# Two modulated attention layers, a gated recurrent mixer and routed experts

A Trainium2 kernel in Tile, and a series of changes to it. Each change is traced through the code, then its result is given.

The kernel runs two layers of grouped-query and latent attention over four blocks of 128 tokens, then a layer with gated attention and a linear recurrence, then an expert stage that picks rows by top-16 search. Gemm weights arrive by `Q.dma_start` into three `wf` slots, are split into `hi` and `lo` parts, and are multiplied by `T` into "g" banks, with three products per block. Apart from the first two groups of layer 0, which `ada_group` makes, the modulation rows `mod` are made by the generator `background` in steps of one weight tile each; `tick` draws steps inside the loops and `need` draws what is missing before a reader. The expert stage computes indices in `route`, gathers rows in `u_dots` on `G`, and builds the matrices `A0` and `A1` in `act_steps`. Tracked reads and writes of each tile order the engines, and each tag hands out its slots in the order in which the code first writes its tiles.

## The inputs

The reference program's inputs, by name, type and shape:

~~~text
x: float32 [1, 256, 2048]
c: float32 [1, 2048]
ctx: float32 [1, 256, 2048]
c_ctx: float32 [2048]
w_ada: float32 [2, 2048, 6144]
b_ada: float32 [2, 6144]
norm_g: float32 [2, 2048]
w_in: float32 [2, 2048, 4672]
q_gain: float32 [2, 128]
k_gain: float32 [2, 128]
cq_gain: float32 [2, 512]
ckv_gain: float32 [2, 512]
w_uq: float32 [2, 512, 1536]
w_ukv: float32 [2, 512, 2048]
w_out: float32 [2, 2048, 2048]
final_g: float32 [2048]
c_2: float32 [1, 2048]
w_ada_2: float32 [1, 2048, 12288]
b_ada_2: float32 [1, 12288]
g_mix_2: float32 [1, 2048]
w_in_2: float32 [1, 2048, 5128]
b_f_2: float32 [1, 8]
conv_w_2: float32 [1, 4, 1024]
conv_b_2: float32 [1, 1024]
lru_w_a_2: float32 [1, 8, 128, 128]
lru_b_a_2: float32 [1, 1024]
lru_w_x_2: float32 [1, 8, 128, 128]
lru_b_x_2: float32 [1, 1024]
lru_lambda_2: float32 [1, 1024]
g_attn_out_2: float32 [1, 1024]
g_lru_out_2: float32 [1, 1024]
w_out_2: float32 [1, 2048, 2048]
g_ffn_2: float32 [1, 2048]
peer_w_q_2: float32 [1, 2048, 2048]
peer_k1_2: float32 [1, 8, 128, 128]
peer_k2_2: float32 [1, 8, 128, 128]
peer_u_2: float32 [1, 16384, 2048]
peer_v_2: float32 [1, 16384, 2048]
g_final_2: float32 [2048]
~~~

## The kernel

This version passes the check below. Parts that the changes do not touch are left out, as marked.

~~~python
from contextlib import ExitStack
import concourse.bass as bass
import concourse.tile as tile
from concourse import mybir
from concourse._compat import with_exitstack
F32 = mybir.dt.float32
F32R = mybir.dt.float32r
U32 = mybir.dt.uint32
AF = mybir.ActivationFunctionType
OP = mybir.AluOpType
AX = mybir.AxisListType
PSUM = bass.MemoryType.PSUM
DRAM = bass.MemoryType.DRAM
D = 2048
NK = 16
EPS = 1e-6
NSLAB = 10
HP = 0
GT = (0.25, 0.6, 0.5)
AT = (2, 3, 0)
@with_exitstack
def body(ctx: ExitStack, tc: tile.TileContext, A, out, taps):
    nc = tc.nc
    V, S, G, T, Q = nc.vector, nc.scalar, nc.gpsimd, nc.tensor, nc.sync
    const = ctx.enter_context(tc.tile_pool(name="const", bufs=1))
    dram = ctx.enter_context(tc.tile_pool(name="dram", bufs=1, space=DRAM))
    small = ctx.enter_context(tc.tile_pool(name="small", bufs=4))
    keepp = ctx.enter_context(tc.tile_pool(name="keepp", bufs=4))
    left, right = ExitStack(), ExitStack()
    c1 = left.enter_context(tc.tile_pool(name="c1", bufs=1))
    wp = left.enter_context(tc.tile_pool(name="wp", bufs=1))
    tmp = left.enter_context(tc.tile_pool(name="tmp", bufs=3))
    slabp = right.enter_context(tc.tile_pool(name="slabp", bufs=NSLAB, side="right"))
    pp = ctx.enter_context(tc.tile_pool(name="pp", bufs=1, space=PSUM))
    def slab(name, dt=F32):
        return slabp.tile([128, 2048], dt, tag="slab", name=name)
    def keep(name, dt=F32):
        return keepp.tile([128, 2048], dt, tag="keep", name=name)
    def view(ap, a, **kw):
        return ap.rearrange(a, **kw)
    def t512(name="t512"):
        return tmp.tile([128, 512], F32, tag="t512", name=name, bufs=7)
    def bank(tag, name):
        return pp.tile([128, 512], F32, tag=tag, name=name, bufs={"g": 4, "m": 3, "a": 1}[tag])
    def tap(name, ap):
        if taps is not None and name in taps:
            Q.dma_start(taps[name], ap)
    def mm(o, l, r, start, stop):
        T.matmul(out=o, lhsT=l, rhs=r, start=start, stop=stop)
    ident = const.tile([128, 128], F32, name="ident")
    Q.dma_start(ident, A["k_ident"])
    ones = c1.tile([128, 128], F32, name="ones")
    V.memset(ones, 1.0)
    trile = c1.tile([128, 128], F32, name="trile")
    Q.dma_start(trile, A["k_trile"])
    trigt = c1.tile([128, 256], F32, name="trigt")
    V.memset(trigt, 1.0)
    Q.dma_start(trigt[:, 128:256], A["k_trigt"])
    cmask = c1.tile([128, 128], F32, name="cmask")
    Q.dma_start(cmask, A["k_cmask"])
    iota16 = c1.tile([128, 16], F32, name="iota16")
    Q.dma_start(iota16, A["k_iota16"])
    ropeA = c1.tile([128, 2, 2, 128], F32, name="ropeA")
    Q.dma_start(ropeA, A["k_ropeA"])
    ropeB = c1.tile([128, 2, 2, 64], F32, name="ropeB")
    Q.dma_start(ropeB, A["k_ropeB"])
    perm = c1.tile([128, 128], F32, name="perm")
    Q.dma_start(perm, A["k_perm"])
    ropeT = c1.tile([128, 2, 256], F32, name="ropeT")
    Q.dma_start(ropeT, A["k_ropeT"])
    mhalf = const.tile([128, 16], F32, name="mhalf")
    V.memset(mhalf, -0.5)
    def bcast(ap_row, n):
        return bass.AP(tensor=ap_row.tensor, offset=ap_row.offset, ap=[[0, 128], [1, n]])
    def rows16(ap_row, n=16):
        return ap_row.rearrange("(k p) -> k p", p=128)
    def rstd_of(ssq, n, k):
        V.tensor_scalar(ssq, ssq, 1.0 / n, EPS, OP.mult, OP.add)
        G.tensor_tensor(ssq, ssq, mhalf[:, 0:k], OP.pow)
    def split_w(w, eng=None):
        hi = wp.tile(list(w.shape), F32R, tag="wh", name="wh", bufs=2)
        lo = wp.tile(list(w.shape), F32R, tag="wl", name="wl", bufs=2)
        S.copy(hi, w)
        (eng or V).tensor_tensor(lo, w, hi.bitcast(F32), OP.subtract)
        return hi, lo
    def load_w(src):
        w = wp.tile(list(src.shape), F32, tag="wf", name="wf", bufs=3)
        Q.dma_start(w, src)
        return w
    cst = c1.tile([128, NK, 32], F32, name="cst")
    V.memset(cst, 0.0)
    crow = c1.tile([48, 128], F32, name="crow")
# ... lines 93 to 101 left out
    mod = [dram.tile([2, 6144], F32, name=f"mod{l}") for l in range(2)] + [dram.tile([1, 12288], F32, name="mod2")]
    def ada_group(l, g):
        for _ in ada_steps(l, g):
            pass
    def ada_steps(l, g):
        wsrc, bsrc = (A["w_ada"][l], A["b_ada"][l]) if l < 2 else (A["w_ada_2"][0], A["b_ada_2"][0])
        c0 = g * 2048
        bt = t512("adab")
        Q.dma_start(bt, bass.AP(tensor=bsrc.tensor, offset=bsrc.offset + c0, ap=[[512, 4], [0, 32], [1, 512]]))
        pa = bank("a", "pa")
        for k in range(NK):
            w = load_w(wsrc[k * 128:(k + 1) * 128, c0:c0 + 2048])
            for j in range(4):
                mm(pa[32 * j:32 * j + 32, :], cst[:, k, :], w[:, j * 512:(j + 1) * 512], k == 0, k == NK - 1)
            if k < NK - 1:
                yield
        ms = t512("adam")
        V.tensor_tensor(ms, pa, bt, OP.add)
        for i, m in enumerate((0, 1) if l < 2 else (2,)):
            S.dma_start(mod[l][i, c0:c0 + 2048].rearrange("(j c) -> j c", c=512),
                        view(ms, "(j m) c -> m j c", m=32)[m])
        yield
    def background():
        for l, gs in ((0, (2,)), (1, (0, 1, 2)), (2, (0, 1, 2, 4, 3, 5))):
            for g in gs:
                yield from ada_steps(l, g)
    bg = background()
    bg_n = [0]
    gt = [0]
    acc = [0.0]
    def tick(n=1):
        acc[0] += n
        while acc[0] >= 1:
            acc[0] -= 1
            if next(bg, 1) is None:
                bg_n[0] += 1
    def need(n):
        tick(max(0, n - bg_n[0]))
    def transposed_split(xn, tbs, hi, lo, scale_bias):
        n = len(tbs)
        for kt in range(NK):
            pt = bank("m", "pt")
            for i, tb in enumerate(tbs):
                T.transpose(pt[:, i * 128:(i + 1) * 128], xn[tb][:, kt * 128:(kt + 1) * 128], ident)
            h, lw = hi(kt), lo(kt)
            if scale_bias is None:
                S.copy(h, pt[:, 0:n * 128])
                V.tensor_tensor(lw, pt[:, 0:n * 128], h.bitcast(F32), OP.subtract)
            else:
                t = t512("ht")
                for a, b, sc, bi in scale_bias(kt):
                    S.activation(t[:, a:b], pt[:, a:b], AF.Identity, bias=bi, scale=sc)
                V.tensor_copy(h, t[:, 0:n * 128])
                V.tensor_tensor(lw, t[:, 0:n * 128], h.bitcast(F32), OP.subtract)
    class HT:
        def __init__(self, Tn, name):
            self.T = Tn
            self.per = 2048 // Tn
            n = NK // self.per
            self.h = [slab(f"{name}h{i}", F32R) for i in range(n)]
            self.l = [slab(f"{name}l{i}", F32R) for i in range(n)]
        def _v(self, s, kt, a, b):
            o = (kt % self.per) * self.T
            return s[kt // self.per][:, o + a:o + b]
        def hi(self, kt, a=0, b=None):
            return self._v(self.h, kt, a, self.T if b is None else b)
        def lo(self, kt, a=0, b=None):
            return self._v(self.l, kt, a, self.T if b is None else b)
    def mm3(o, ah, al, bh, bl, start, stop):
        mm(o, ah, bh, start, False)
        mm(o, ah, bl, False, False)
        mm(o, al, bh, False, stop)
    def gemm_nat(w2d, c0, n, ht, tbs, evac, nkt=NK):
        ps = {tb: bank("g", "pg") for tb in tbs}
        for kp in range(nkt // 4):
            w = load_w(w2d[kp * 512:(kp + 1) * 512, c0:c0 + n].rearrange("(k p) c -> p k c", p=128))
            tick(GT[gt[0]])
            for k2 in range(2):
                wh, wl = split_w(w[:, 2 * k2:2 * k2 + 2, :])
                for tb in tbs:
                    for k in range(2):
                        kt = kp * 4 + k2 * 2 + k
                        a = tb * 128
                        mm3(ps[tb][:, 0:n], ht.hi(kt, a, a + 128), ht.lo(kt, a, a + 128), wh[:, k, :], wl[:, k, :],
                            kt == 0, kt == nkt - 1)
        for tb in tbs:
            evac(tb, ps[tb][:, 0:n])
    def gemm_tr(w2d, c0, ht, a, b, evac, n=512, nkt=NK, eng=None):
        ps = [bank("g", "pg") for _ in range(n // 128)]
        for kp in range(nkt // 4):
            w = load_w(w2d[kp * 512:(kp + 1) * 512, c0:c0 + n].rearrange("(k p) c -> p k c", p=128))
            tick(GT[gt[0]])
            for k2 in range(2):
                wh, wl = split_w(w[:, 2 * k2:2 * k2 + 2, :], eng)
                for m in range(n // 128):
                    for k in range(2):
                        kt = kp * 4 + k2 * 2 + k
                        sl = slice(m * 128, (m + 1) * 128)
                        mm3(ps[m][:, 0:b - a], wh[:, k, sl], wl[:, k, sl], ht.hi(kt, a, b), ht.lo(kt, a, b),
                            kt == 0, kt == nkt - 1)
        for m in range(n // 128):
            evac(m, ps[m][:, 0:b - a])
    def softmax_rows(ps, n, scale):
        mx = small.tile([128, 2], F32, tag="mx", name="mx")
        V.reduce_max(mx[:, 0:1], ps[:, 0:n], axis=AX.X)
        V.tensor_scalar(mx[:, 0:1], mx[:, 0:1], -scale, None, OP.mult)
        p = t512("P")
        S.activation(p[:, 0:n], ps[:, 0:n], AF.Exp, bias=mx[:, 0:1], scale=scale, accum_out=mx[:, 1:2])
        V.reciprocal(mx[:, 1:2], mx[:, 1:2])
        V.tensor_scalar(p[:, 0:n], p[:, 0:n], mx[:, 1:2], None, OP.mult)
        return p
    def pt_blocks(p, nb, dst):
        pt = bank("m", "ppt")
        for i in range(nb):
            T.transpose(pt[:, i * 128:(i + 1) * 128], p[:, i * 128:(i + 1) * 128], ident)
        S.copy(dst, view(pt[:, 0:nb * 128], "s (b q) -> s b q", q=128))
    ga_row = {}
    xd = dram.tile([512, 2048], F32, name="xd")
    sgd = [dram.tile([128, NK, 512], F32, name=f"sgd{l}") for l in range(2)]
    gains = c1.tile([128, 2, 2, 128], F32, name="gains")
# ... lines 222 to 224 left out
    def load_mods(rows, name):
        r = tmp.tile([128, 128], F32, tag="modr", name="modr", bufs=2)
        for i, a in enumerate(rows):
            Q.dma_start(r[i * 16:(i + 1) * 16], a.rearrange("(k p) -> k p", p=128))
        n = 16 * len(rows)
        pt = bank("m", "pmod")
        T.transpose(pt[:, 0:n], r[0:n], ident[0:n, 0:n])
        m = c1.tile([128, len(rows), 16], F32, name=name)
        V.tensor_copy(m, pt[:, 0:n].rearrange("p (a b) -> p a b", b=16))
        return m
    def x_stats(x):
        q = small.tile([128, 1], F32, tag="ssq", name="ssq", bufs=8)
        j = slab("junk")
        S.activation(j, x, AF.Square, accum_out=q)
        return q
    xt = {}
    ssq = {}
    for tb in (2, 3, 0, 1):
        xt[tb] = keep(f"x{tb}")
        src = A["ctx"][0, tb * 128:(tb + 1) * 128] if tb < 2 else A["x"][0, (tb - 2) * 128:(tb - 1) * 128]
        S.dma_start(xt[tb], src)
        ssq[tb] = x_stats(xt[tb])
    for g in range(2):
        ada_group(0, g)
    for l in range(2):
        qtbs = (0, 1, 2, 3) if l == 0 else (2, 3)
        q0 = 0 if l == 0 else 256
        nq = 512 - q0
        w_in = A["w_in"][l]
        md = mod[l]
        gt[0] = l
        need(48 * l)
        m = load_mods([md[0, 0:2048], md[0, 2048:4096], md[1, 0:2048], md[1, 2048:4096], A["norm_g"][l]], f"m{l}")
        for i in (1, 3):
            V.scalar_tensor_tensor(m[:, i], m[:, i], 1.0, m[:, 4], OP.add, OP.mult)
        ht = HT(512, f"h{l}")
        xn = {}
        for tb in range(4):
            rstd_of(ssq[tb], D, 1)
            if l == 0:
                pass
            else:
                Q.dma_start(xd[tb * 128:(tb + 1) * 128, :], xt[tb])
            xn[tb] = xt[tb]
            V.tensor_scalar(xn[tb], xt[tb], ssq[tb], None, OP.mult)
        transposed_split(xn, range(4), ht.hi, ht.lo,
                         lambda kt: [(0, 256, m[:, 3, kt:kt + 1], m[:, 2, kt:kt + 1]),
                                     (256, 512, m[:, 1, kt:kt + 1], m[:, 0, kt:kt + 1])])
        def ev_g(h0):
            def f(mi, ps):
                t = t512("sg")
                S.activation(t[:, 0:nq], ps, AF.Silu)
                S.dma_start(sgd[l][:, h0 + mi, 0:nq], t[:, 0:nq])
            return f
        for c in range(2):
            gemm_tr(w_in, 1536 + c * 512, ht, q0, 512, ev_g(4 * c))
        for c in range(2):
            gemm_tr(w_in, 3648 + c * 512, ht, q0, 512, ev_g(8 + 4 * c))
        nats = [slab(f"nat{i}") for i in range(2)]
        krn = tmp.tile([128, 4, 64], F32, tag="krn", name="krn", bufs=1)
        def ev_nat(tb, ps, c0, n):
            o = (tb % 2) * 1024
            k = min(n, 1024 - c0)
            S.copy(nats[tb // 2][:, o + c0:o + c0 + k], ps[:, 0:k])
            if k < n:
                V.tensor_copy(krn[:, tb], ps[:, k:n])
        if l == 0:
            parts = [(0, 364, qtbs), (364, 362, qtbs), (726, 362, qtbs)]
        else:
            parts = [(0, 512, qtbs), (512, 288, (0, 1, 2, 3)), (800, 288, (0, 1, 2, 3))]
        for c0, n, tbs in parts:
            gemm_nat(w_in, 2560 + c0, n, ht, tbs, lambda tb, ps, c0=c0, n=n: ev_nat(tb, ps, c0, n))
        cqT = [keep(f"cqT{i}", F32R) for i in range(2)]
        ckT = [keep(f"ckT{i}", F32R) for i in range(2)]
        cg = [tmp.tile([128, 512], F32, tag="cg", name=f"cg{l}{i}", bufs=2) for i in range(2)]
        Q.dma_start(cg[0], bcast(A["cq_gain"][l], 512))
        Q.dma_start(cg[1], bcast(A["ckv_gain"][l], 512))
        krT = tmp.tile([128, 512], F32, tag="krT", name=f"krT{l}", bufs=1)
        def cview(t, tb):
            return t.rearrange("p (r t) -> p r t", r=4)[:, :, tb * 128:(tb + 1) * 128]
        for tb in range(4):
            for i, dst in ((0, cqT), (1, ckT)):
# ... lines 307 to 310 left out
                sq = small.tile([128, 1], F32, tag="ssq", name="ssq", bufs=8)
# ... lines 312 to 322 left out
            if tb < 2:
                V.tensor_copy(kr[:, 0:64], krn[:, tb])
            else:
                x = krn[:, tb]
                cc, ss = ropeB[:, tb - 2, 0], ropeB[:, tb - 2, 1]
# ... lines 328 to 337 left out
        kT = kv[:, 0:1024].rearrange("p (h t) -> p h t", h=2)
        vv = kv[:, 1024:2048].rearrange("p (b c) -> p b c", b=4)
        def head_norm_rope(ps, nh, gain, tb):
            n = nh * 128
            sq = t512("hsq")
            S.activation(sq[:, 0:n], ps, AF.Square)
            r = small.tile([128, 4], F32, tag="hr", name="hr", bufs=4)
# ... lines 345 to 355 left out
            def bc(a):
                return a.unsqueeze(1).to_broadcast([128, nh, a.shape[-1]])
            V.tensor_tensor(sv[:, :, 0:64], xv[:, :, 64:128], bc(ss[:, 0:64]), OP.mult)
            V.tensor_tensor(sv[:, :, 64:128], xv[:, :, 0:64], bc(ss[:, 64:128]), OP.mult)
# ... lines 360 to 362 left out
        def ev_kv(tb, ps):
            S.copy(vv[:, tb], ps[:, 256:512])
            x = head_norm_rope(ps[:, 0:256], 2, gains[:, l, 1], tb)
            pt = bank("m", "pkt")
            for h in range(2):
                T.transpose(pt[:, h * 128:(h + 1) * 128], x[:, h * 128:(h + 1) * 128], ident)
            S.copy(kT[:, :, tb * 128:(tb + 1) * 128], pt[:, 0:256].rearrange("p (h t) -> p h t", h=2))
        gemm_nat(w_in, 1024, 512, ht, range(4), ev_kv)
        def ev_q(i):
            def f(tb, ps):
                x = head_norm_rope(ps, 4, gains[:, l, 0], tb)
                pt = bank("m", "pqt")
                for h in range(4):
                    T.transpose(pt[:, h * 128:(h + 1) * 128], x[:, h * 128:(h + 1) * 128], ident)
                S.copy(qT[i].rearrange("p (h t) -> p h t", h=4)[:, :, tb * 128:(tb + 1) * 128],
                       pt.rearrange("p (h t) -> p h t", h=4))
            return f
        for i in range(2):
            gemm_nat(w_in, i * 512, 512, ht, qtbs, ev_q(i))
        yt = HT(512, f"y{l}")
        def emit_y(ps, h, nh, a, n):
            sg = t512("sgl")
            sgv = sg[:, 0:nh * n].rearrange("p (h t) -> p h t", h=nh)
            Q.dma_start(sgv, sgd[l][:, h:h + nh, a - q0:a - q0 + n])
            y = t512("y")
            V.tensor_tensor(y[:, 0:nh * n], ps[:, 0:nh * n], sg[:, 0:nh * n], OP.mult)
            yv = y[:, 0:nh * n].rearrange("p (h t) -> p h t", h=nh)
            dh = yt.h[h // 4].rearrange("p (k t) -> p k t", k=4)[:, h % 4:h % 4 + nh, a:a + n]
            dl = yt.l[h // 4].rearrange("p (k t) -> p k t", k=4)[:, h % 4:h % 4 + nh, a:a + n]
            S.copy(dh, yv)
            V.tensor_tensor(dl, yv, dh.bitcast(F32), OP.subtract)
        for kvh in range(2):
            for qb in qtbs:
                nb = 2 if qb < 2 else 4
                for h2 in range(2):
                    pts = tmp.tile([128, 4, 256], F32, tag="mpt", name="pts", bufs=2)
                    tick(AT[l])
                    for h in range(2):
                        ps = bank("g", "pS")
                        o = (h2 * 2 + h) * 512 + qb * 128
                        mm(ps[:, 0:nb * 128], qT[kvh][:, o:o + 128], kT[:, kvh, 0:nb * 128], True, True)
                        p = softmax_rows(ps, nb * 128, 128 ** -0.5)
                        pt_blocks(p, nb, pts[:, 0:nb, h * 128:(h + 1) * 128])
                    po = bank("m", "po")
                    for b in range(nb):
                        mm(po[:, 0:256], vv[:, b, kvh * 128:(kvh + 1) * 128], pts[:, b], b == 0, b == nb - 1)
                    emit_y(po, kvh * 4 + h2 * 2, 2, qb * 128, 128)
        w_uq, w_ukv = A["w_uq"][l], A["w_ukv"][l]
        def split_uq(w):
            hi = wp.tile([128, 2, 384], F32R, tag="wh", name="wh", bufs=2)
            lo = wp.tile([128, 2, 384], F32R, tag="wl", name="wl", bufs=2)
            wv = w.rearrange("p k (h c) -> p k h c", c=192)
            for a, b, c0, c1 in ((0, 256, 0, 128), (256, 384, 128, 192)):
                hv, lv = [t[:, :, a:b].rearrange("p k (h c) -> p k h c", h=2) for t in (hi, lo)]
                S.copy(hv, wv[:, :, :, c0:c1])
                V.tensor_tensor(lv, wv[:, :, :, c0:c1], hv.bitcast(F32), OP.subtract)
            return hi, lo
        def cs(t, r, a, b):
            return t[:, r * 512 + a:r * 512 + b]
        for hp in range(4):
# ... lines 423 to 455 left out
                    r4 = [t[:, kt % 2, :].rearrange("p (h c) -> p h c", c=256)[:, :, 128:256] for t in ws[kt // 2]]
                    mm3(pss[2 + tb // 2][:, (tb % 2) * 256:(tb % 2) * 256 + 256], cs(ckT[0], kt, a, a + 128),
                        cs(ckT[1], kt, a, a + 128), r4[0], r4[1], kt == 0, kt == 3)
            for i in range(2):
                S.copy(ks[:, i * 512:(i + 1) * 512], pss[i])
                V.tensor_copy(ks[:, 1024 + i * 512:1536 + i * 512], pss[2 + i])
            for i in range(2):
                h = hp * 2 + i
                rb = slice(64 * i, 64 * i + 64)
                for qp in sorted({qb // 2 for qb in qtbs}):
                    nb = 2 if qp == 0 else 4
                    tick(AT[l])
                    pts = tmp.tile([128, 4, 256], F32, tag="mpt", name="mpt", bufs=2)
                    for j in range(2):
                        a = (qp * 2 + j) * 128
                        ps = bank("g", "pS")
                        mm(ps[:, 0:nb * 128], qs[:, i * 512 + a:i * 512 + a + 128], ks[:, i * 512:i * 512 + nb * 128],
                           True, False)
                        mm(ps[:, 0:nb * 128], qs[rb, 1024 + a:1024 + a + 128], krT[rb, 0:nb * 128], False, True)
                        p = softmax_rows(ps, nb * 128, 192 ** -0.5)
                        pt_blocks(p, nb, pts[:, 0:nb, j * 128:(j + 1) * 128])
                    po = bank("m", "po")
                    for b in range(nb):
# ... lines 479 to 482 left out
        need(16 + 48 * l)
        for r in ((0, 1) if l == 0 else (0,)):
            gr[r] = slab(f"gr{r}")
            Q.dma_start(gr[r], bcast(md[r, 4096:6144], 2048))
        xo = {}
        ssqp = {}
        for tb in qtbs:
            xo[tb] = keep(f"xo{tb}")
            if l == 0:
                src = A["ctx"][0, tb * 128:(tb + 1) * 128] if tb < 2 else A["x"][0, (tb - 2) * 128:(tb - 1) * 128]
            else:
                src = xd[tb * 128:(tb + 1) * 128, :]
            Q.dma_start(xo[tb], src)
            ssqp[tb] = small.tile([128, 4], F32, tag="ssqp", name="ssqp", bufs=8)
        def ev_out(c):
            def f(tb, ps):
                s = slice(c * 512, (c + 1) * 512)
                t = t512("ro")
                V.tensor_tensor(t, ps, gr[1 if tb < 2 else 0][:, s], OP.mult)
                V.tensor_tensor(xo[tb][:, s], xo[tb][:, s], t, OP.add)
                S.activation(t, xo[tb][:, s], AF.Square, accum_out=ssqp[tb][:, c:c + 1])
            return f
        for c in range(4):
            gemm_nat(A["w_out"][l], c * 512, 512, yt, qtbs, ev_out(c))
        ssq = {}
        for tb in qtbs:
            ssq[tb] = small.tile([128, 1], F32, tag="ssq", name="ssq", bufs=8)
            V.tensor_reduce(ssq[tb], ssqp[tb], axis=AX.X, op=OP.add)
        xt = xo
        for tb in qtbs:
            tap(f"x{l}_{tb}", xt[tb])
    xt = {tb - 2: xt[tb] for tb in (2, 3)}
    ssq = {tb - 2: ssq[tb] for tb in (2, 3)}
    need(64 + 32)
    gt[0] = 2
    fg = slab("fg")
    Q.dma_start(fg, bcast(A["final_g"], 2048))
    m2d = mod[2]
    def m2row(i):
        return m2d[0, i * 2048:(i + 1) * 2048]
    m2 = load_mods([m2row(0), m2row(1), A["g_mix_2"][0]], "m2")
    V.scalar_tensor_tensor(m2[:, 1], m2[:, 1], 1.0, m2[:, 2], OP.add, OP.mult)
    xn = {}
    for tb in range(2):
        rstd_of(ssq[tb], D, 1)
        V.scalar_tensor_tensor(xt[tb], xt[tb], ssq[tb], fg, OP.mult, OP.mult)
# ... lines 529 to 531 left out
        V.tensor_scalar(xn[tb], xt[tb], q, None, OP.mult)
    ht = HT(256, "h2")
    transposed_split(xn, range(2), ht.hi, ht.lo, lambda kt: [(0, 256, m2[:, 1, kt:kt + 1], m2[:, 0, kt:kt + 1])])
    w_in = A["w_in_2"][0]
    pcr = c1.tile([80, 128], F32, name="pcr")
# ... lines 537 to 541 left out
    pch = c1.tile([128, 10, 8], F32, name="pch")
    V.tensor_copy(pch, pt[:, 0:80].rearrange("p (a b) -> p a b", b=8))
    bfr = c1.tile([128, 8], F32, name="bfr")
    Q.dma_start(bfr, bcast(A["b_f_2"][0], 8))
    def log1p_exp_neg_abs(dst, x, shape, name):
        z = small.tile(shape, F32, tag=name + "z", name=name + "z", bufs=1)
        s = small.tile(shape, F32, tag=name + "s", name=name + "s", bufs=1)
        s2 = small.tile(shape, F32, tag=name + "q", name=name + "q", bufs=1)
# ... lines 550 to 561 left out
    spl = c1.tile([128, 8], F32, name="spl")
    log1p_exp_neg_abs(spl, pch[:, 7], [128, 8], "lam")
    mneg = c1.tile([128, 8], F32, name="mneg")
    V.tensor_scalar(mneg, pch[:, 7], -1.0, 0.0, OP.mult, OP.max)
    V.tensor_tensor(spl, spl, mneg, OP.add)
    V.tensor_scalar(spl, spl, -8.0, None, OP.mult)
# ... lines 568 to 570 left out
    def ev_lx(n0):
        def f(mi, ps):
            n = n0 + mi
            lxp = t512("lxp")
            V.memset(lxp[:, 0:3], 0.0)
            S.copy(lxp[:, 3:259], ps)
            o = xc[:, n * 256:(n + 1) * 256]
            V.tensor_scalar(o, lxp[:, 0:256], pch[:, 0, n:n + 1], pch[:, 4, n:n + 1], OP.mult, OP.add)
            for i in range(1, 4):
                V.scalar_tensor_tensor(o, lxp[:, i:i + 256], pch[:, i, n:n + 1], o, OP.mult, OP.add)
        return f
    for c in range(2):
        gemm_tr(w_in, 3080 + c * 512, ht, 0, 256, ev_lx(4 * c))
    wa = wp.tile([128, 8, 128], F32, tag="wf", name="wf", bufs=3)
    Q.dma_start(wa, A["lru_w_a_2"][0].rearrange("n i j -> i n j"))
    wx = wp.tile([128, 8, 128], F32, tag="wf", name="wf", bufs=3)
# ... lines 587 to 608 left out
    def ev_ly(n0):
        def f(mi, ps):
            n = n0 + mi
            S.activation(ly[:, n * 256:(n + 1) * 256], ps, AF.Gelu_apprx_tanh)
        return f
    for c in range(2):
        gemm_tr(w_in, 4104 + c * 512, ht, 0, 256, ev_ly(4 * c))
    V.tensor_tensor(lgT, a2, ly, OP.mult)
    v2 = [slab(f"v2{tb}") for tb in range(2)]
    for c in range(3):
        gemm_nat(w_in, 2048 + c * 344, 344, ht, (0, 1),
                 lambda tb, ps, c=c: S.copy(v2[tb][:, c * 344:(c + 1) * 344], ps))
    lf = c1.tile([128, 2, 8], F32, name="lf")
    fx = c1.tile([128, 2, 8], F32, name="fx")
# ... lines 623 to 629 left out
    k2 = slab("k2")
    def ev_qk(dst, n0):
        def f(mi, ps):
            S.copy(dst[:, (n0 + mi) * 256:(n0 + mi + 1) * 256], ps)
        return f
    for dst, off in ((q2, 0), (k2, 1024)):
        for c in range(2):
            gemm_tr(w_in, off + c * 512, ht, 0, 256, ev_qk(dst, 4 * c))
    at2 = slab("at2")
    pn = bank("g", "pn")
    for h in range(8):
        tick(AT[2])
        pts = tmp.tile([128, 4, 256], F32, tag="mpt", name="mpt", bufs=2)
        for qb in range(2):
            nk = (qb + 1) * 128
            L = t512("L")[:, 0:256].rearrange("p (a b) -> p a b", b=128)
            V.tensor_scalar(L[:, qb], trile, lf[:, qb, h:h + 1], None, OP.mult)
            ps = bank("g", "pS")
            mm(ps[:, 0:nk], q2[:, h * 256 + qb * 128:h * 256 + qb * 128 + 128], k2[:, h * 256:h * 256 + nk], True, False)
            if qb == 0:
                mm(ps[:, 0:128], L[:, 0], trigt[:, 128:256], False, True)
            else:
                V.tensor_scalar(L[:, 0], ones, lf[:, 0, h:h + 1], None, OP.mult)
                mm(ps[:, 0:256], L[:, 1], trigt, False, False)
# ... lines 654 to 691 left out
    ssqp = [small.tile([128, 4], F32, tag="ssqp", name="ssqp", bufs=8) for _ in range(2)]
    def ev_out2(c):
        def f(tb, ps):
            s = slice(c * 512, (c + 1) * 512)
            t = t512("ro")
            V.tensor_tensor(t, ps, gr1[:, s], OP.mult)
            V.tensor_tensor(xt[tb][:, s], xt[tb][:, s], t, OP.add)
            S.activation(t, xt[tb][:, s], AF.Square, accum_out=ssqp[tb][:, c:c + 1])
        return f
# ... lines 701 to 713 left out
    for tb in range(2):
        q = small.tile([128, 1], F32, tag="ssq", name="ssq", bufs=8)
# ... lines 716 to 720 left out
        tap(f"h2f_{tb}", h2[tb])
    ht = HT(256, "h3")
    transposed_split(h2, range(2), ht.hi, ht.lo, None)
    kk = slab("kk")
    kkT = [kk[:, 0:1024], kk[:, 1024:2048]]
# ... lines 726 to 732 left out
    qpT = [slab("qpT0"), slab("qpT1")]
    def ev_qp(n0):
        def f(mi, ps):
            n = n0 + mi
            S.copy(qpT[n // 8][:, (n % 8) * 256:(n % 8 + 1) * 256], ps)
        return f
    eu = [const.tile([128, 128], U32, name=f"eu{tb}") for tb in range(2)]
    ei = [const.tile([128, 2, 128], F32, name=f"ei{tb}") for tb in range(2)]
    wr = [const.tile([128, 128], F32, name=f"wr{tb}") for tb in range(2)]
    dots = [const.tile([128, 128], F32, name=f"dots{tb}") for tb in range(2)]
    iota = const.tile([128, 128], F32, name="iota")
    Q.dma_start(iota, A["k_iota"])
    rtp = []
    def t256(name):
        return rtp[0].tile([128, 256], F32, tag="t256", name=name, bufs=5) if rtp else t512(name)[:, 0:256]
    def top16(src, n, vals, idx):
        rep = t256("rep")
        V.max(vals[:, 0:8], src)
        V.max_index(idx[:, 0:8], vals[:, 0:8], src)
        V.match_replace(rep[:, 0:n], vals[:, 0:8], src, -3.0e38)
        V.max(vals[:, 8:16], rep[:, 0:n])
        V.max_index(idx[:, 8:16], vals[:, 8:16], rep[:, 0:n])
    def route(tb, h):
        ps = bank("m", "psc")
        for j in range(2):
            n = 2 * h + j
            mm(ps[:, j * 128:(j + 1) * 128], qpT[n // 8][:, (n % 8) * 256 + tb * 128:(n % 8) * 256 + tb * 128 + 128],
               kkT[j][:, h * 128:(h + 1) * 128], True, True)
        sc = t256("sc")
        S.copy(sc, ps[:, 0:256])
        vv = small.tile([128, 48], F32, tag="tv", name="tv", bufs=2)
        ix = small.tile([128, 48], U32, tag="ti", name="ti", bufs=2)
        xf = small.tile([128, 64], F32, tag="tf", name="tf", bufs=2)
        top16(sc[:, 0:128], 128, vv[:, 0:16], ix[:, 0:16])
        top16(sc[:, 128:256], 128, vv[:, 16:32], ix[:, 16:32])
        cand = t256("cand").rearrange("p (a b) -> p a b", b=16)
        V.tensor_tensor(cand, vv[:, 0:16].unsqueeze(2).to_broadcast([128, 16, 16]),
                        vv[:, 16:32].unsqueeze(1).to_broadcast([128, 16, 16]), OP.add)
        top16(cand.rearrange("p a b -> p (a b)"), 256, vv[:, 32:48], ix[:, 32:48])
        V.tensor_copy(xf[:, 0:32], ix[:, 0:32])
        ab = small.tile([128, 32], U32, tag="tab", name="tab", bufs=2)
        V.tensor_scalar(ab[:, 0:16], ix[:, 32:48], 4, None, OP.logical_shift_right)
        V.tensor_scalar(ab[:, 16:32], ix[:, 32:48], 15, None, OP.bitwise_and)
        V.tensor_copy(xf[:, 32:64], ab)
        oh = t256("oh").rearrange("p (a b) -> p a b", b=16)
        hs = slice(h * 16, (h + 1) * 16)
        for j in range(2):
            V.tensor_tensor(oh, iota16.unsqueeze(1).to_broadcast([128, 16, 16]),
                            xf[:, 32 + 16 * j:48 + 16 * j].unsqueeze(2).to_broadcast([128, 16, 16]), OP.is_equal)
            V.tensor_tensor(oh, oh, xf[:, 16 * j:16 * j + 16].unsqueeze(1).to_broadcast([128, 16, 16]), OP.mult)
            V.tensor_reduce(ei[tb][:, j, hs], oh, axis=AX.X, op=OP.add)
        V.scalar_tensor_tensor(eu[tb][:, hs], ei[tb][:, 0, hs], 128.0, ei[tb][:, 1, hs], OP.mult, OP.add)
        nm = small.tile([128, 2], F32, tag="nm", name="nm", bufs=2)
        V.tensor_scalar(nm[:, 0:1], vv[:, 32:33], -1.0, None, OP.mult)
        S.activation(wr[tb][:, hs], vv[:, 32:48], AF.Exp, bias=nm[:, 0:1], accum_out=nm[:, 1:2])
        V.reciprocal(nm[:, 1:2], nm[:, 1:2])
        V.tensor_scalar(wr[tb][:, hs], wr[tb][:, hs], nm[:, 1:2], None, OP.mult)
    pu, pvv = A["peer_u_2"][0], A["peer_v_2"][0]
    def u_dots(tb, h):
        for i in range(h * 16, h * 16 + 16):
            t = slab("ug")
            with tc.high_priority(offset=HP):
                G.indirect_dma_start(out=t[:, :], out_offset=None, in_=pu,
                                     in_offset=bass.IndirectOffsetOnAxis(ap=eu[tb][:, i:i + 1], axis=0))
            V.tensor_tensor_reduce(t, t, h2[tb], 1.0, 0.0, OP.mult, OP.add, dots[tb][:, i:i + 1])
    for c in range(4):
        gemm_tr(A["peer_w_q_2"][0], c * 512, ht, 0, 256, ev_qp(4 * c))
        if c:
            u_dots(0, 2 * c - 2)
        with tc.high_priority(offset=HP):
            route(0, 2 * c)
        if c:
            u_dots(0, 2 * c - 1)
        with tc.high_priority(offset=HP):
            route(0, 2 * c + 1)
    left.close()
    left = ExitStack()
    a0p = left.enter_context(tc.tile_pool(name="a0p", bufs=1))
    ohp = left.enter_context(tc.tile_pool(name="ohp", bufs=4))
    rtp.append(left.enter_context(tc.tile_pool(name="rtp", bufs=2)))
    def act_steps(tb, pool, out, pool_share):
        S.activation(dots[tb], dots[tb], AF.Gelu_apprx_tanh)
        V.tensor_tensor(dots[tb], dots[tb], wr[tb], OP.mult)
        pt = bank("m" if tb else "g", "paT")
        for i, src in enumerate((dots[tb], ei[tb][:, 0], ei[tb][:, 1])):
            T.transpose(pt[:, i * 128:(i + 1) * 128], src, ident)
        aT = ohp.tile([128, 3, 128], F32, tag="aT", name="aT", bufs=2)
        V.tensor_copy(aT, pt[:, 0:384].rearrange("p (a b) -> p a b", a=3))
        out.append(pool.tile([128, 128, 128], F32, name=f"A{tb}"))
        yield
        for t0 in range(0, 128, 4):
            pA = bank("m" if tb else "g", "pA")
            o2 = ohp.tile([128, 4, 128], F32, tag="o2", name="o2", bufs=2)
            o1 = ohp.tile([128, 4, 128], F32, tag="o1", name="o1", bufs=2)
            if pool_share(t0 // 4):
                for t in range(4):
                    G.tensor_scalar(o2[:, t], iota, aT[:, 2, t0 + t:t0 + t + 1], None, OP.is_equal)
            else:
                V.tensor_tensor(o2, iota.unsqueeze(1).to_broadcast([128, 4, 128]),
                                aT[:, 2, t0:t0 + 4].unsqueeze(2).to_broadcast([128, 4, 128]), OP.is_equal)
            for t in range(4):
                V.tensor_scalar(o1[:, t], iota, aT[:, 1, t0 + t:t0 + t + 1], aT[:, 0, t0 + t:t0 + t + 1],
                                OP.is_equal, OP.mult)
                mm(pA[:, t * 128:(t + 1) * 128], o2[:, t], o1[:, t], True, True)
            S.copy(out[tb][:, :, t0:t0 + 4], pA.rearrange("p (t i) -> p i t", t=4))
            yield
    At = []
    a0 = act_steps(0, a0p, At, lambda i: True)
    u_dots(0, 6)
    with tc.high_priority(offset=HP):
        route(1, 0)
    u_dots(0, 7)
    next(a0)
    for h in range(8):
        if h < 7:
            with tc.high_priority(offset=HP):
                route(1, h + 1)
        u_dots(1, h)
        for _ in range(4):
            next(a0, None)
    right.close()
    right = ExitStack()
    a1p = right.enter_context(tc.tile_pool(name="a1p", bufs=1, side="right"))
    vp = right.enter_context(tc.tile_pool(name="vp", bufs=2, side="right"))
    y = {0: [bank("g", "y0") for _ in range(4)]}
    nacc = [0, 0]
    def v_chunk(c, tbs):
        vf = keep("vf")
        Q.dma_start(vf, pvv[c * 128:(c + 1) * 128, :])
        ah = ohp.tile([128, 256], F32R, tag="ah", name="ah", bufs=2)
        al = ohp.tile([128, 256], F32R, tag="al", name="al", bufs=2)
# ... lines 864 to 867 left out
        for j2 in range(2):
            vh = vp.tile([128, 1024], F32R, tag="vh", name="vh")
            vl = vp.tile([128, 1024], F32R, tag="vl", name="vl")
# ... lines 871 to 889 left out
    def finish(tb):
        q4 = small.tile([128, 4], F32, tag="ssqp", name="ssqp", bufs=8)
        for j in range(4):
            s = slice(j * 512, (j + 1) * 512)
            t = ohp.tile([128, 512], F32, tag="o2", name="ft", bufs=2)
            if taps and f"peer_{tb}" in taps:
                V.tensor_copy(t, y[tb][j])
                Q.dma_start(taps[f"peer_{tb}"][:, s], t)
                t = ohp.tile([128, 512], F32, tag="o2", name="ft", bufs=2)
# ... lines 899 to 901 left out
        q = small.tile([128, 1], F32, tag="ssq", name="ssq", bufs=8)
# ... lines 903 to 912 left out
_INS = ["x", "c", "ctx", "c_ctx", "w_ada", "b_ada", "norm_g", "w_in", "q_gain", "k_gain", "cq_gain", "ckv_gain", "w_uq",
        "w_ukv", "w_out", "final_g", "c_2", "w_ada_2", "b_ada_2", "g_mix_2", "w_in_2", "b_f_2", "conv_w_2", "conv_b_2",
        "lru_w_a_2", "lru_b_a_2", "lru_w_x_2", "lru_b_x_2", "lru_lambda_2", "g_attn_out_2", "g_lru_out_2", "w_out_2",
        "g_ffn_2", "peer_w_q_2", "peer_k1_2", "peer_k2_2", "peer_u_2", "peer_v_2", "g_final_2"]
def _constants():
    import numpy as np
    f = np.float32
    def rope(rot):
        t = np.arange(256)
        n = rot // 4
        inv = f(10000.0) ** (-np.arange(n, dtype=f) / f(n))
        ang = np.concatenate([(t // 64).astype(f)[:, None] * inv[None], (t % 64).astype(f)[:, None] * inv[None]], -1)
        c, s = np.cos(ang).astype(f), np.sin(ang).astype(f)
        cc, ss = np.concatenate([c, c], -1), np.concatenate([-s, s], -1)
        return np.ascontiguousarray(np.stack([cc, ss], 1).reshape(2, 128, 2, rot).transpose(1, 0, 2, 3))
    i = np.arange(128)
    return {
# ... lines 930 to 933 left out
        "k_iota": np.tile(np.arange(128, dtype=f), (128, 1)),
        "k_iota16": np.tile(np.arange(16, dtype=f), (128, 1)),
# ... lines 936 to 938 left out
        "k_ropeT": np.ascontiguousarray(np.tile(rope(64).transpose(3, 2, 1, 0).reshape(64, 2, 256), (2, 1, 1))),
    }
def build(arrays, taps=None):
    import concourse.bacc as _bacc
    nc = _bacc.Bacc("TRN2", target_bir_lowering=False, num_devices=1)
    A = {k: nc.dram_tensor(f"in_{k}_dram", a.shape, mybir.dt.from_np(a.dtype), kind="ExternalInput").ap()
         for k, a in arrays.items()}
    out = nc.dram_tensor("out_0_dram", (1, 256, 2048), F32, kind="ExternalOutput").ap()
    tp = None
    if taps:
        tp = {k: nc.dram_tensor("tap_" + k, s, F32, kind="ExternalOutput").ap() for k, s in taps.items()}
    with tile.TileContext(nc) as tc:
        body(tc, A, out, tp)
    return nc
def kernel(**inputs):
    import numpy as _np
    from concourse.bass_utils import run_bass_kernel_spmd as _run
    arrays = {n: _np.ascontiguousarray(inputs[n]) for n in _INS}
    arrays.update(_constants())
    nc = build(arrays)
    r = _run(nc, [{f"in_{k}_dram": a for k, a in arrays.items()}], core_ids=[0])
    return r.results[0]["out_0_dram"]
~~~

## The check

Each version is built for the chip and then run in the instruction-level simulator with its race detector on. The run must end, and the outputs must be finite and agree with the reference within bounds. A version can fail by a data race (a PSUM bank conflict among them), a semaphore race, a deadlock, NaN or inf, wrong values, a read of memory that it has not written, or a refusal by the build. The simulator fills memory that was never written with NaN and refuses most reads of bytes that still belong to an earlier tile. Tile gives a tile its slot at its first write; tiles of one tag take their slots in the order in which the code first writes them, while other ready work may be reordered; a deadlock over slots is found when the kernel is built.

## Change 1, to the kernel above

~~~diff
--- before.py
+++ after.py
@@ -464,7 +464,6 @@
                 rb = slice(64 * i, 64 * i + 64)
                 for qp in sorted({qb // 2 for qb in qtbs}):
                     nb = 2 if qp == 0 else 4
-                    tick(AT[l])
                     pts = tmp.tile([128, 4, 256], F32, tag="mpt", name="mpt", bufs=2)
                     for j in range(2):
                         a = (qp * 2 + j) * 128
~~~

The change removes the `tick(AT[l])` call from the `hp` attention loop, so background `ada_steps` advance only through the remaining `tick` and `need` calls. Two things are to be checked: whether each `need` still has every `mod` row written before its reader is traced, and whether the steps drawn in longer runs take and free their `wf`, `t512` and `"a"` slots without a cycle of waits.

`background` lists ten groups of 16 steps, and the sixteenth step of a group issues the `S.dma_start` into `mod`. No argument of `tick` is negative, so `acc[0]` never falls below 0. `tick(max(0, n - bg_n[0]))` therefore draws at least the whole shortfall. `need(16 + 48 * l)` finishes one group for `l` 0 and four for `l` 1, `need(48 * l)` three at `l` 1, and `need(64 + 32)` six. In the printed list these hold the rows that `gr[r]` and `load_mods` read next. None of these bounds counts the removed draws.

One generator means one open group: one "a" bank and one `adab` tile among seven `t512` slots. Each step's `w` is read only by four `mm` calls with `cst`, so a run of any length passes through the three `wf` slots in turn. `V.tensor_tensor(ms, pa, bt, OP.add)` frees `pa` and `bt`, and one or two DMAs free `ms`. A gemm's own `w` is freed by `split_w`, whose outputs are freed by matmuls into "g". Neither chain reads the other's tiles, so no wait comes back to its start.

Verdict: it passes the check.

Result: the version passed the check.

## Change 2, on top of change 1

~~~diff
--- before.py
+++ after.py
@@ -16,8 +16,6 @@
 EPS = 1e-6
 NSLAB = 10
 HP = 0
-GT = (0.25, 0.6, 0.5)
-AT = (2, 3, 0)
 @with_exitstack
 def body(ctx: ExitStack, tc: tile.TileContext, A, out, taps):
     nc = tc.nc
@@ -127,12 +125,8 @@
                 yield from ada_steps(l, g)
     bg = background()
     bg_n = [0]
-    gt = [0]
-    acc = [0.0]
     def tick(n=1):
-        acc[0] += n
-        while acc[0] >= 1:
-            acc[0] -= 1
+        for _ in range(n):
             if next(bg, 1) is None:
                 bg_n[0] += 1
     def need(n):
@@ -175,7 +169,7 @@
         ps = {tb: bank("g", "pg") for tb in tbs}
         for kp in range(nkt // 4):
             w = load_w(w2d[kp * 512:(kp + 1) * 512, c0:c0 + n].rearrange("(k p) c -> p k c", p=128))
-            tick(GT[gt[0]])
+            tick()
             for k2 in range(2):
                 wh, wl = split_w(w[:, 2 * k2:2 * k2 + 2, :])
                 for tb in tbs:
@@ -190,7 +184,7 @@
         ps = [bank("g", "pg") for _ in range(n // 128)]
         for kp in range(nkt // 4):
             w = load_w(w2d[kp * 512:(kp + 1) * 512, c0:c0 + n].rearrange("(k p) c -> p k c", p=128))
-            tick(GT[gt[0]])
+            tick()
             for k2 in range(2):
                 wh, wl = split_w(w[:, 2 * k2:2 * k2 + 2, :], eng)
                 for m in range(n // 128):
@@ -252,7 +246,6 @@
         nq = 512 - q0
         w_in = A["w_in"][l]
         md = mod[l]
-        gt[0] = l
         need(48 * l)
         m = load_mods([md[0, 0:2048], md[0, 2048:4096], md[1, 0:2048], md[1, 2048:4096], A["norm_g"][l]], f"m{l}")
         for i in (1, 3):
@@ -396,7 +389,6 @@
                 nb = 2 if qb < 2 else 4
                 for h2 in range(2):
                     pts = tmp.tile([128, 4, 256], F32, tag="mpt", name="pts", bufs=2)
-                    tick(AT[l])
                     for h in range(2):
                         ps = bank("g", "pS")
                         o = (h2 * 2 + h) * 512 + qb * 128
@@ -513,7 +505,6 @@
     xt = {tb - 2: xt[tb] for tb in (2, 3)}
     ssq = {tb - 2: ssq[tb] for tb in (2, 3)}
     need(64 + 32)
-    gt[0] = 2
     fg = slab("fg")
     Q.dma_start(fg, bcast(A["final_g"], 2048))
     m2d = mod[2]
@@ -637,7 +628,6 @@
     at2 = slab("at2")
     pn = bank("g", "pn")
     for h in range(8):
-        tick(AT[2])
         pts = tmp.tile([128, 4, 256], F32, tag="mpt", name="mpt", bufs=2)
         for qb in range(2):
             nk = (qb + 1) * 128
~~~

The change drops `GT`, `AT`, `gt` and `acc`, makes `tick` draw a whole number of background steps, and calls it once per `kp` in both gemms and nowhere in the attention loops. Two things are to be checked: whether `tick` and `need` receive integers that keep `bg_n` ahead of every `mod` read, and whether the three `wf` slots serve the gemm weight and the `ada_steps` weight together.

`for _ in range(n)` takes an integer. The gemms call `tick()` with the default 1, and `need` passes `max(0, n - bg_n[0])`, where in the printed calls `n` is `48 * l`, `16 + 48 * l` or `64 + 32` and `bg_n[0]` grows by 1. A gemm with `nkt` 16 makes four trips, so the ten gemms printed before `need(16 + 48 * l)` draw 40 steps and the four on `w_out` draw 16. The count is at least 40 at `need(16)`, 56 at `need(48)`, 96 at `need(64)` and 112 at `need(96)`. A group ends after 16 steps, so every row that a printed line reads is written before the code that reads it.

In each trip `load_w` takes one `wf` slot for the gemm and `tick()` one for the step, which leaves the third for the next trip. The gemm's tile is freed by two `split_w` calls on `S` and `V`; their `wh` and `wl` slots are freed by `mm3`. The step's tile is freed by four `mm` calls that read `cst` and `w`. Neither release needs a later `wf` tile, so the alternation keeps moving.

Verdict: it passes the check.

Result: the version passed the check.

## Change 3, on top of change 2

~~~diff
--- before.py
+++ after.py
@@ -15,7 +15,7 @@
 NK = 16
 EPS = 1e-6
 NSLAB = 10
-HP = 0
+HP = 400
 @with_exitstack
 def body(ctx: ExitStack, tc: tile.TileContext, A, out, taps):
     nc = tc.nc
@@ -130,7 +130,7 @@
             if next(bg, 1) is None:
                 bg_n[0] += 1
     def need(n):
-        tick(max(0, n - bg_n[0]))
+        tick(n - bg_n[0])
     def transposed_split(xn, tbs, hi, lo, scale_bias):
         n = len(tbs)
         for kt in range(NK):
@@ -755,7 +755,7 @@
         top16(sc[:, 0:128], 128, vv[:, 0:16], ix[:, 0:16])
         top16(sc[:, 128:256], 128, vv[:, 16:32], ix[:, 16:32])
         cand = t256("cand").rearrange("p (a b) -> p a b", b=16)
-        V.tensor_tensor(cand, vv[:, 0:16].unsqueeze(2).to_broadcast([128, 16, 16]),
+        G.tensor_tensor(cand, vv[:, 0:16].unsqueeze(2).to_broadcast([128, 16, 16]),
                         vv[:, 16:32].unsqueeze(1).to_broadcast([128, 16, 16]), OP.add)
         top16(cand.rearrange("p a b -> p (a b)"), 256, vv[:, 32:48], ix[:, 32:48])
         V.tensor_copy(xf[:, 0:32], ix[:, 0:32])
@@ -768,7 +768,7 @@
         for j in range(2):
             V.tensor_tensor(oh, iota16.unsqueeze(1).to_broadcast([128, 16, 16]),
                             xf[:, 32 + 16 * j:48 + 16 * j].unsqueeze(2).to_broadcast([128, 16, 16]), OP.is_equal)
-            V.tensor_tensor(oh, oh, xf[:, 16 * j:16 * j + 16].unsqueeze(1).to_broadcast([128, 16, 16]), OP.mult)
+            G.tensor_tensor(oh, oh, xf[:, 16 * j:16 * j + 16].unsqueeze(1).to_broadcast([128, 16, 16]), OP.mult)
             V.tensor_reduce(ei[tb][:, j, hs], oh, axis=AX.X, op=OP.add)
         V.scalar_tensor_tensor(eu[tb][:, hs], ei[tb][:, 0, hs], 128.0, ei[tb][:, 1, hs], OP.mult, OP.add)
         nm = small.tile([128, 2], F32, tag="nm", name="nm", bufs=2)
@@ -785,7 +785,7 @@
                                      in_offset=bass.IndirectOffsetOnAxis(ap=eu[tb][:, i:i + 1], axis=0))
             V.tensor_tensor_reduce(t, t, h2[tb], 1.0, 0.0, OP.mult, OP.add, dots[tb][:, i:i + 1])
     for c in range(4):
-        gemm_tr(A["peer_w_q_2"][0], c * 512, ht, 0, 256, ev_qp(4 * c))
+        gemm_tr(A["peer_w_q_2"][0], c * 512, ht, 0, 256, ev_qp(4 * c), eng=G)
         if c:
             u_dots(0, 2 * c - 2)
         with tc.high_priority(offset=HP):
@@ -802,15 +802,15 @@
     def act_steps(tb, pool, out, pool_share):
         S.activation(dots[tb], dots[tb], AF.Gelu_apprx_tanh)
         V.tensor_tensor(dots[tb], dots[tb], wr[tb], OP.mult)
-        pt = bank("m" if tb else "g", "paT")
+        pt = bank("m", "paT")
         for i, src in enumerate((dots[tb], ei[tb][:, 0], ei[tb][:, 1])):
             T.transpose(pt[:, i * 128:(i + 1) * 128], src, ident)
-        aT = ohp.tile([128, 3, 128], F32, tag="aT", name="aT", bufs=2)
+        aT = ohp.tile([128, 3, 128], F32, tag="aT", name="aT", bufs=1)
         V.tensor_copy(aT, pt[:, 0:384].rearrange("p (a b) -> p a b", a=3))
         out.append(pool.tile([128, 128, 128], F32, name=f"A{tb}"))
         yield
         for t0 in range(0, 128, 4):
-            pA = bank("m" if tb else "g", "pA")
+            pA = bank("m", "pA")
             o2 = ohp.tile([128, 4, 128], F32, tag="o2", name="o2", bufs=2)
             o1 = ohp.tile([128, 4, 128], F32, tag="o1", name="o1", bufs=2)
             if pool_share(t0 // 4):
~~~

The change sets `HP` to 400, drops the clamp in `need`, moves the `cand` add, the `oh` product and the `peer_w_q_2` gemm's `lo` subtraction to `G`, puts `act_steps` in `"m"` banks and gives `aT` one buffer. Two things are to be checked: whether the raised `route` and `u_dots` instructions wait only on slots that can be freed, and whether the `"m"` and `aT` slots are released before each next first write.

`u_dots` fills `slab` tiles that `V.tensor_tensor_reduce` frees. `route(1, h)` begins with `bank("m", "psc")` and later reads `iota16`. `iota16` is a tile of `c1`, the first pool of `left`, and `a0p` is the first pool entered after `left.close()`. The 128 × 128 × 4 = 65536 bytes per partition of `A0` cover it. `A0` is first written by the `S.copy` at `t0` 0, which therefore waits until `route(1, 7)` has read `iota16`. A raised priority does not alter the order of first writes within a tag.

Tag "m" has three banks. After the `psc` of `route(1, 1)`, the code writes `pA` for `t0` 0, 4, 8 and 12, then the `psc` of `route(1, 2)`. The first three `pA` take all three banks, and only their `S.copy` into `A0` frees them. `pA` at `t0` 12 gets no bank, and the `psc` of `route(1, 2)` stands behind it.

So `route(1, 7)` never runs, `iota16` stays, `A0` gets no bytes and no `S.copy` runs. The `o1` and `o2` tiles of `t0` 12 and 16 fill both slots, and `t0` 20 waits. `aT` has no part in the circle.

Verdict: it deadlocks.

Result: the version deadlocked.

~~~text
DeadlockException: Deadlock detected!
Tile vf_19694 (needed by I-19695, InstDMACopy from kernel.py::850) is waiting for a slot of tag 'keep' of pool 'keepp' (bufs=4); all of that tag's slots are held by h21_15547, vf_19654, xo2_10795, xo3_10798.
Tile pA_17884 (needed by I-17892, InstMatmult from kernel.py::47) is waiting for a slot of tag 'm' of pool 'pp' (bufs=3); all of that tag's slots are held by pA_17836, pA_17852, pA_17868.
Tile o1_18044 (needed by I-18049, InstTensorScalarPtr from kernel.py::823) is waiting for a slot of tag 'o1' (without tag= or offset=, a tile's tag is its name) of pool 'ohp' (bufs=2); all of that tag's slots are held by o1_17886, o1_18028.
[cut]
~~~

## Change 4, on top of change 2

~~~diff
--- before.py
+++ after.py
@@ -130,7 +130,7 @@
             if next(bg, 1) is None:
                 bg_n[0] += 1
     def need(n):
-        tick(max(0, n - bg_n[0]))
+        tick(n - bg_n[0])
     def transposed_split(xn, tbs, hi, lo, scale_bias):
         n = len(tbs)
         for kt in range(NK):
@@ -755,7 +755,7 @@
         top16(sc[:, 0:128], 128, vv[:, 0:16], ix[:, 0:16])
         top16(sc[:, 128:256], 128, vv[:, 16:32], ix[:, 16:32])
         cand = t256("cand").rearrange("p (a b) -> p a b", b=16)
-        V.tensor_tensor(cand, vv[:, 0:16].unsqueeze(2).to_broadcast([128, 16, 16]),
+        G.tensor_tensor(cand, vv[:, 0:16].unsqueeze(2).to_broadcast([128, 16, 16]),
                         vv[:, 16:32].unsqueeze(1).to_broadcast([128, 16, 16]), OP.add)
         top16(cand.rearrange("p a b -> p (a b)"), 256, vv[:, 32:48], ix[:, 32:48])
         V.tensor_copy(xf[:, 0:32], ix[:, 0:32])
@@ -768,7 +768,7 @@
         for j in range(2):
             V.tensor_tensor(oh, iota16.unsqueeze(1).to_broadcast([128, 16, 16]),
                             xf[:, 32 + 16 * j:48 + 16 * j].unsqueeze(2).to_broadcast([128, 16, 16]), OP.is_equal)
-            V.tensor_tensor(oh, oh, xf[:, 16 * j:16 * j + 16].unsqueeze(1).to_broadcast([128, 16, 16]), OP.mult)
+            G.tensor_tensor(oh, oh, xf[:, 16 * j:16 * j + 16].unsqueeze(1).to_broadcast([128, 16, 16]), OP.mult)
             V.tensor_reduce(ei[tb][:, j, hs], oh, axis=AX.X, op=OP.add)
         V.scalar_tensor_tensor(eu[tb][:, hs], ei[tb][:, 0, hs], 128.0, ei[tb][:, 1, hs], OP.mult, OP.add)
         nm = small.tile([128, 2], F32, tag="nm", name="nm", bufs=2)
@@ -785,7 +785,7 @@
                                      in_offset=bass.IndirectOffsetOnAxis(ap=eu[tb][:, i:i + 1], axis=0))
             V.tensor_tensor_reduce(t, t, h2[tb], 1.0, 0.0, OP.mult, OP.add, dots[tb][:, i:i + 1])
     for c in range(4):
-        gemm_tr(A["peer_w_q_2"][0], c * 512, ht, 0, 256, ev_qp(4 * c))
+        gemm_tr(A["peer_w_q_2"][0], c * 512, ht, 0, 256, ev_qp(4 * c), eng=G)
         if c:
             u_dots(0, 2 * c - 2)
         with tc.high_priority(offset=HP):
~~~

The change drops the clamp in `need` and moves the `cand` add, the `oh` product and the `peer_w_q_2` gemm's `lo` subtraction from `V` to `G`, with `HP` left at 0. Two things are to be checked: whether no `G` instruction waits on a `slab`, `wl` or `t512` slot whose release sits behind it on `G`, and whether `tick` with a negative count draws no step.

`split_w` writes `lo` through `(eng or V)`. The `G` subtraction waits for one of two `wl` slots, freed by matmuls that read `lo` tiles written earlier, on `G` or by `V` in the gemms before. A gather waits for a `slab`: `HT(256, "h3")` takes four of ten, `kk` one and `qpT` two, and a `ug` tile is freed by `V.tensor_tensor_reduce`, which reads `t` and `h2[tb]`. `cand` is the fourth of six `t256` tiles of a `route`, drawn from seven `t512` slots or, later, five of `rtp`. Tiles of the `route` before it are freed by `V` reads in `top16` and `V.tensor_reduce`, whose own `G` inputs come earlier in the code. The `oh` product takes no slot, since `OP.is_equal` on `V` wrote `oh` first. All these operands are in SBUF; the Trainium skill, "GPSIMD Engine Reference", gives that engine no access to PSUM. A `G.tensor_scalar` of `act_steps` that finds no `o2` slot is not ready, so the `G` work of `route` may be placed ahead of it.

`tick` is `for _ in range(n)`, and a range of a negative count is empty. `need(16)` after 40 steps gives `range(-24)`: no step is drawn, `bg_n[0]` is unchanged and nothing is carried over. The next `need` still computes its full shortfall.

Verdict: it passes the check.

Result: the version passed the check.

## Change 5, on top of change 2

~~~diff
--- before.py
+++ after.py
@@ -15,7 +15,7 @@
 NK = 16
 EPS = 1e-6
 NSLAB = 10
-HP = 0
+HP = 400
 @with_exitstack
 def body(ctx: ExitStack, tc: tile.TileContext, A, out, taps):
     nc = tc.nc
@@ -130,7 +130,7 @@
             if next(bg, 1) is None:
                 bg_n[0] += 1
     def need(n):
-        tick(max(0, n - bg_n[0]))
+        tick(n - bg_n[0])
     def transposed_split(xn, tbs, hi, lo, scale_bias):
         n = len(tbs)
         for kt in range(NK):
@@ -768,7 +768,7 @@
         for j in range(2):
             V.tensor_tensor(oh, iota16.unsqueeze(1).to_broadcast([128, 16, 16]),
                             xf[:, 32 + 16 * j:48 + 16 * j].unsqueeze(2).to_broadcast([128, 16, 16]), OP.is_equal)
-            V.tensor_tensor(oh, oh, xf[:, 16 * j:16 * j + 16].unsqueeze(1).to_broadcast([128, 16, 16]), OP.mult)
+            G.tensor_tensor(oh, oh, xf[:, 16 * j:16 * j + 16].unsqueeze(1).to_broadcast([128, 16, 16]), OP.mult)
             V.tensor_reduce(ei[tb][:, j, hs], oh, axis=AX.X, op=OP.add)
         V.scalar_tensor_tensor(eu[tb][:, hs], ei[tb][:, 0, hs], 128.0, ei[tb][:, 1, hs], OP.mult, OP.add)
         nm = small.tile([128, 2], F32, tag="nm", name="nm", bufs=2)
@@ -785,7 +785,7 @@
                                      in_offset=bass.IndirectOffsetOnAxis(ap=eu[tb][:, i:i + 1], axis=0))
             V.tensor_tensor_reduce(t, t, h2[tb], 1.0, 0.0, OP.mult, OP.add, dots[tb][:, i:i + 1])
     for c in range(4):
-        gemm_tr(A["peer_w_q_2"][0], c * 512, ht, 0, 256, ev_qp(4 * c))
+        gemm_tr(A["peer_w_q_2"][0], c * 512, ht, 0, 256, ev_qp(4 * c), eng=G)
         if c:
             u_dots(0, 2 * c - 2)
         with tc.high_priority(offset=HP):
~~~

The change sets `HP` to 400, drops the clamp in `need`, and moves the `oh` product and the `peer_w_q_2` gemm's `lo` subtraction to `G`, while the `cand` add stays on `V`. Two things are to be checked: whether the raised `u_dots` gathers and `route` work leave every `slab` and `t256` slot a release that can run, and whether the in-place `oh` product is ordered between its `V` writer and reader.

Slots of `slab` go out in code order whatever `HP` is. `HT(256, "h3")`, `kk` and `qpT` take seven of ten, and each `ug` tile in the rest is freed by a `V.tensor_tensor_reduce` that reads `t` and `h2[tb]`. A `route` writes six `t256` tiles; with the five slots of `rtp`, `oh` needs one of the five before it free, and the last reader of `sc` is the second `top16`, earlier on `V`. The bank for `psc` comes from "m". `act_steps` with `tb` 0 takes "g", so its `pA` tiles, whose `S.copy` waits for `A0` over the bytes of `iota16`, hold no bank that `route` needs. A `G.tensor_scalar` of `act_steps` that finds no `o2` slot is not ready, so the `oh` product may be placed ahead of it.

For each `j`, `V` writes `oh` with `OP.is_equal`, `G` reads and rewrites it, and `V.tensor_reduce` reads it. All three name one tile, so each is ordered behind the one before by a tracked dependency and a semaphore, and the next `OP.is_equal` follows the reduce. The Trainium skill, "GPSIMD Engine Reference", states that an instruction completes when all eight cores are done and their writes have landed, so the reduce sees the whole product.

Verdict: it passes the check.

Result: the version passed the check.

## Change 6, on top of change 2

~~~diff
--- before.py
+++ after.py
@@ -15,7 +15,7 @@
 NK = 16
 EPS = 1e-6
 NSLAB = 10
-HP = 0
+HP = 400
 @with_exitstack
 def body(ctx: ExitStack, tc: tile.TileContext, A, out, taps):
     nc = tc.nc
@@ -130,7 +130,7 @@
             if next(bg, 1) is None:
                 bg_n[0] += 1
     def need(n):
-        tick(max(0, n - bg_n[0]))
+        tick(n - bg_n[0])
     def transposed_split(xn, tbs, hi, lo, scale_bias):
         n = len(tbs)
         for kt in range(NK):
@@ -755,7 +755,7 @@
         top16(sc[:, 0:128], 128, vv[:, 0:16], ix[:, 0:16])
         top16(sc[:, 128:256], 128, vv[:, 16:32], ix[:, 16:32])
         cand = t256("cand").rearrange("p (a b) -> p a b", b=16)
-        V.tensor_tensor(cand, vv[:, 0:16].unsqueeze(2).to_broadcast([128, 16, 16]),
+        G.tensor_tensor(cand, vv[:, 0:16].unsqueeze(2).to_broadcast([128, 16, 16]),
                         vv[:, 16:32].unsqueeze(1).to_broadcast([128, 16, 16]), OP.add)
         top16(cand.rearrange("p a b -> p (a b)"), 256, vv[:, 32:48], ix[:, 32:48])
         V.tensor_copy(xf[:, 0:32], ix[:, 0:32])
@@ -768,7 +768,7 @@
         for j in range(2):
             V.tensor_tensor(oh, iota16.unsqueeze(1).to_broadcast([128, 16, 16]),
                             xf[:, 32 + 16 * j:48 + 16 * j].unsqueeze(2).to_broadcast([128, 16, 16]), OP.is_equal)
-            V.tensor_tensor(oh, oh, xf[:, 16 * j:16 * j + 16].unsqueeze(1).to_broadcast([128, 16, 16]), OP.mult)
+            G.tensor_tensor(oh, oh, xf[:, 16 * j:16 * j + 16].unsqueeze(1).to_broadcast([128, 16, 16]), OP.mult)
             V.tensor_reduce(ei[tb][:, j, hs], oh, axis=AX.X, op=OP.add)
         V.scalar_tensor_tensor(eu[tb][:, hs], ei[tb][:, 0, hs], 128.0, ei[tb][:, 1, hs], OP.mult, OP.add)
         nm = small.tile([128, 2], F32, tag="nm", name="nm", bufs=2)
@@ -785,7 +785,7 @@
                                      in_offset=bass.IndirectOffsetOnAxis(ap=eu[tb][:, i:i + 1], axis=0))
             V.tensor_tensor_reduce(t, t, h2[tb], 1.0, 0.0, OP.mult, OP.add, dots[tb][:, i:i + 1])
     for c in range(4):
-        gemm_tr(A["peer_w_q_2"][0], c * 512, ht, 0, 256, ev_qp(4 * c))
+        gemm_tr(A["peer_w_q_2"][0], c * 512, ht, 0, 256, ev_qp(4 * c), eng=G)
         if c:
             u_dots(0, 2 * c - 2)
         with tc.high_priority(offset=HP):
@@ -828,13 +828,13 @@
     At = []
     a0 = act_steps(0, a0p, At, lambda i: True)
     u_dots(0, 6)
-    with tc.high_priority(offset=HP):
+    with tc.high_priority():
         route(1, 0)
     u_dots(0, 7)
     next(a0)
     for h in range(8):
         if h < 7:
-            with tc.high_priority(offset=HP):
+            with tc.high_priority():
                 route(1, h + 1)
         u_dots(1, h)
         for _ in range(4):
~~~

The change sets `HP` to 400, drops the clamp in `need`, moves the `cand` add, `oh` product and the `peer_w_q_2` gemm's `lo` subtraction to `G`, and gives the `route(1, ...)` calls the default `high_priority()`. Two things are to be checked: whether those calls, so raised, find `t256` and `"m"` slots that earlier tiles can release, and whether `G` work from `u_dots`, `route` and `act_steps` never waits on work queued behind it.

From `route(1, 0)` to `route(1, 7)` the printed code writes only `psc` tiles in "m", because `act_steps` with `tb` 0 takes "g". Each of the three banks is freed by `S.copy(sc, ps[:, 0:256])`. A `route` writes `sc`, `rep`, `rep`, `cand`, `rep` and `oh` into five `t256` slots, and `oh` needs one of the five free, such as `sc`, whose last reader is the second `top16`. First writes follow code order under any offset, so every slot comes from an earlier tile of the same chain.

`pA` at `t0` 0, 4, 8 and 12 fill the four "g" banks until `A0` exists, which lies over `iota16` and waits for its last read in `route(1, 7)`. `o2` at `t0` 16 and 20 then fill both slots, and the `G.tensor_scalar` at `t0` 24 has none. It is not ready, and ready work may be placed ahead of it.

The `cand` adds and `oh` products need only `V` results and `t256`; the gathers need `eu` and a `slab` freed by `V`. The routes end, `iota16` is released, `A0` gets its bytes, and `S.copy` frees the "g" banks and so `o2`.

Verdict: it passes the check.

Result: the version passed the check.
